# Modulated norm, windowed attention with sinks, causal convolution, gated output projection

A Trainium2 kernel in raw Bass, and a series of changes to it. Each change is traced through the code, then its result is given.

The kernel normalizes and modulates 1024 tokens, projects them with `w_in`, and keeps each fp32 operand of its projections as two parts in `h` and `wts` that three matmuls combine. Attention runs over eight blocks of 128 tokens in a software pipeline: in trip n the tensor engine transposes q and k of block n - 2 into `tr`, the scalar engine copies them to `qT` and `kT`, and the scores of the current and the previous block's keys are merged into `sel0` or `sel1`. For block n - 4 the probabilities are transposed through `tr` into `pcur`, Pool splits them into `pprev` and `pcur`, and `times_v` multiplies both with `v` into `pv`. Between these steps the vector engine works through the convolution, a few entries of `conv_order` at a time. Every engine has its own instruction stream, and counted semaphores, most with a prefix for the engine that raises them, order reads and writes between the streams.

## The inputs

The reference program's inputs, by name, type and shape:

~~~text
x: float32 [1, 1024, 1024]
c: float32 [1, 1024]
w_ada: float32 [1, 1024, 3072]
b_ada: float32 [1, 3072]
norm_w: float32 [1, 1024]
w_in: float32 [1, 1024, 2816]
q_norm_w: float32 [1, 64]
k_norm_w: float32 [1, 64]
sinks: float32 [1, 8]
conv_w: float32 [1, 31, 512]
conv_b: float32 [1, 512]
ln_w: float32 [1, 512]
ln_b: float32 [1, 512]
w_out: float32 [1, 1024, 1024]
~~~

## The kernel

This version passes the check below. Parts that the changes do not touch are left out, as marked.

~~~python
from contextlib import ExitStack
import numpy as np
import concourse.bass as bass
from concourse import mybir
F32 = mybir.dt.float32
F32R = mybir.dt.float32r
U8 = mybir.dt.uint8
ALU = mybir.AluOpType
ACT = mybir.ActivationFunctionType
AX = mybir.AxisListType
P = 128
D = 1024
S = 1024
HALF = 512
KT = D // P
NT = S // P
DH = 64
NH = 8
NKV = 2
GRP = NH // NKV
TAPS = 31
PAD = TAPS - 1
ZW = S + 32
NCT = 4
EPS = 1e-6
FILL = -1.0e38
U = 256
Q0, K0, GA0, A0, G0, GB0 = 0, 512, 768, 1280, 1792, 2304
def build(nc, x, c, w_ada, b_ada, norm_w, w_in, q_norm_w, k_norm_w, sinks,
          conv_w, conv_b, ln_w, ln_b, w_out, rope_rows, out):
    base = 16512
    def at(name, shape, dtype, offset):
        return nc.alloc_sbuf_tensor_at(name, [P] + shape, dtype, offset=base + offset)
    H_AT, W_AT, RAW_AT, XG_AT, C_AT, S_AT = 0, 65536, 131072, 143360, 176128, 201216
    Z_AT = W_AT
    h = at("h", [2, KT, S], F32R, H_AT)
    wts = at("wts", [4, 2, KT, U], F32R, W_AT)
    sel0 = at("sel0", [NH, P], F32, Z_AT)
    pcur = [at("pcur0", [GRP, P], F32, Z_AT + 4096), at("pcur1", [GRP, P], F32, XG_AT + 24576)]
    pprev = [at("pprev0", [GRP, P], F32, Z_AT + 6144), at("pprev1", [GRP, P], F32, XG_AT + 26624)]
    rot0 = at("rot0", [10 * DH], F32, Z_AT + 8192)
    rot1 = at("rot1", [10 * DH], F32, Z_AT + 10752)
    rot2 = at("rot2", [10 * DH], F32, Z_AT + 13312)
    lnA = at("lnA", [S], F32, Z_AT)
    lnB = at("lnB", [S], F32, Z_AT + 4096)
    vrows = at("vrows", [P], F32, Z_AT)
    cwrows = at("cwrows", [512], F32, Z_AT + 512)
    h32 = at("h32", [2, HALF], F32, Z_AT + 2560)
    junk = at("junk", [D], F32, Z_AT + 6656)
    ada_acc = at("ada_acc", [2, 2, 2, P], F32, Z_AT + 10752)
    vrows2 = at("vrows2", [P], F32, Z_AT + 14848)
    gacc = at("gacc", [D], F32, Z_AT + 10752)
    gdiag = at("gdiag", [NT, P], F32, Z_AT + 8192)
    raw = at("raw", [3, 1024], F32, RAW_AT)
    xs = at("xs", [NT, D], F32, XG_AT)
    att = at("att", [NCT, S], F32, XG_AT)
    gb = at("gb", [NCT, S], F32, XG_AT + 16384)
    sel1 = at("sel1", [NH, P], F32, XG_AT + 16384 + 12288)
# ... lines 59 to 107 left out
    C_C, C_NW, C_SH, C_SC, C_GT, C_CB, C_LW, C_LB = 0, 8, 16, 24, 32, 40, 44, 48
    with ExitStack() as ctx:
        def psum(name, shape):
            return ctx.enter_context(nc.psum_tensor(name, [P] + shape, F32))
        def sem(name):
            return ctx.enter_context(nc.semaphore(name))
# ... lines 114 to 117 left out
        s_vec, s_cw, s_bc = sem("s_vec"), sem("s_cw"), sem("s_bc")
        s_x = [sem(f"s_x{t}") for t in range(NT)]
        s_slab = [[sem(f"s_slab{i}{e}") for e in range(2)] for i in range(2)]
        s_raw = [sem(f"s_raw{i}") for i in range(3)]
        s_rope = sem("s_rope")
        s_xr = [sem(f"s_xr{t}") for t in range(NT)]
        s_out = sem("s_out")
        g_const, g_rsx, g_tab = sem("g_const"), sem("g_rsx"), sem("g_tab")
        g_rs, g_mask = sem("g_rs"), sem("g_mask")
        g_blk0, g_link = sem("g_blk0"), sem("g_link")
        d_ylo, d_fin = sem("d_ylo"), sem("d_fin")
        d_sum, g_rstd, d_gp = sem("d_sum"), sem("g_rstd"), sem("d_gp")
        p_rows, p_xT, p_ada, p_main = sem("p_rows"), sem("p_xT"), sem("p_ada"), sem("p_main")
        p_gcol, p_gbc, p_T, p_S, p_PT, p_PV = sem("p_gcol"), sem("p_gbc"), sem("p_T"), sem("p_S"), sem("p_PT"), sem("p_PV")
        p_mean, p_var, p_bc, p_out = sem("p_mean"), sem("p_var"), sem("p_bc"), sem("p_out")
        d_wlo = sem("d_wlo")
        a_cols, a_ssx, a_h32, a_hi, a_tanh = sem("a_cols"), sem("a_ssx"), sem("a_h32"), sem("a_hi"), sem("a_tanh")
        a_v, a_pt, a_exp, a_qT, a_sel = sem("a_v"), sem("a_pt"), sem("a_exp"), sem("a_qT"), sem("a_sel")
        a_pn, a_att, a_yhi, a_gbc, a_sq, a_ty = sem("a_pn"), sem("a_att"), sem("a_yhi"), sem("a_gbc"), sem("a_sq"), sem("a_ty")
        a_link, a_prod = sem("a_link"), sem("a_prod")
        g_add = [sem(f"g_add{i}") for i in range(18)]
        a_neg = sem("a_neg")
        d_cact, d_xn, d_ada, a_ab, d_hlo = sem("d_cact"), sem("d_xn"), sem("d_ada"), sem("a_ab"), sem("d_hlo")
        d_glu, d_conv, d_gcol, d_ss, d_rope = sem("d_glu"), sem("d_conv"), sem("d_gcol"), sem("d_ss"), sem("d_rope")
        d_prod = sem("d_prod")
        d_cp, d_nmx, d_rden, d_gate, d_ya = sem("d_cp"), sem("d_nmx"), sem("d_rden"), sem("d_gate"), sem("d_ya")
        d_gdiag, d_sq, d_dm, d_var, d_ldiag, d_e, d_v, d_yb, d_o, d_link = (
            sem("d_gdiag"), sem("d_sq"), sem("d_dm"), sem("d_var"), sem("d_ldiag"), sem("d_e"), sem("d_v"),
            sem("d_yb"), sem("d_o"), sem("d_link"))
        units = [(w_in, A0), (w_in, G0), (w_in, G0 + U), (w_in, A0 + U), (w_in, Q0), (w_in, Q0 + U), (w_in, K0),
                 (w_in, GB0), (w_in, GB0 + U), (w_in, GA0), (w_in, GA0 + U),
# ... lines 149 to 153 left out
        def slab_due(k):
            return 32 * (k // 4 + 1)
        def slab_of(k, ct):
            return slabs[k // 2 % 2][:, ct, :, k % 2 * P:(k % 2 + 1) * P]
        def sums_done(k, i):
            return 7 * k + i + 1
        EARLY = 4
# ... lines 161 to 175 left out
        ADDED = [i for i, (u, p) in enumerate(pieces) if u in (4, 5, 8, 9, 10, 11, 12, 13, 14)]
        LATER = [0, 1, 2, 3, 4, 5, 6, 7, 12, 13, 14, 15]
# ... lines 178 to 202 left out
        def whalf(i, part):
            u, p = pieces[i]
            if i < EARLY:
                return wts[:, slots[0]:slots[0] + 2, part, 2 * p:2 * p + 2, :]
            return wts[:, slots[u], part, 4 * p:4 * p + 4, :]
        def raw_half(i):
            src = raw[:, raw_at["w", i] % 3, :]
            if i < EARLY:
                return src.rearrange("p (e k n) -> p e k n", e=2, k=2)
            return src.rearrange("p (k n) -> p k n", k=4)
# ... lines 213 to 223 left out
        def conv_done(i, what, a=0):
            return conv_order.index((i, what, a)) + 1
        y_order = [(k, half) for first in (0, NCT) for half in range(2) for k in range(first, first + NCT)]
        def y_src(k, sl):
            return att[:, k, sl] if k < NCT else gb[:, k - NCT, sl]
# ... lines 229 to 232 left out
        def parted(ap):
            return ap.rearrange("p (m b) -> p b m", b=2)
        def z_parted(i, half):
            first = PAD // 2 + half * (HALF // 2)
            return z[:, i, :].rearrange("p (b m) -> p b m", b=2)[:, :, first:first + HALF // 2]
        def conv_half(i, half):
            return conv_out[i].rearrange("p (b m) -> p b m", b=2)[:, :, half * (HALF // 2):(half + 1) * (HALF // 2)]
        def swish_buffer(i, what):
            first = 0 if what == "tanh" else HALF
            return sq[1 + 2 * (i % 2)][:, first:first + HALF].rearrange("p (b m) -> p b m", b=2)
# ... lines 243 to 286 left out
            def load_rope(t):
                if t:
                    sp.wait_ge(g_tab, t)
                sp.dma_start(ropr[:, :], rope_rows[t * P:(t + 1) * P, :]).then_inc(s_rope, 16)
# ... lines 291 to 315 left out
        def _(gp):
            linked = [0]
            def link(ins):
                linked[0] += 1
                ins.then_inc(g_link, 1)
                gp.wait_ge(g_link, linked[0])
# ... lines 322 to 324 left out
            gp.affine_select(out=ident[:, :], in_=ones[:, :], compare_op=ALU.is_equal, fill=0.0,
                             base=0, pattern=[[-1, P]], channel_multiplier=1).then_inc(g_const, 1)
            link(gp.affine_select(out=junk[:, 0:P], in_=ones[:, :], compare_op=ALU.is_gt, fill=0.0,
                                  base=0, pattern=[[1, P]], channel_multiplier=-1))
            gp.tensor_copy(later[:, :], junk[:, 0:P]).then_inc(g_const, 1)
            def rms_x(t):
                gp.wait_ge(a_ssx, t + 1)
                link(gp.tensor_scalar(tiny[:, t:t + 1], ssx[:, t:t + 1], 1.0 / D, EPS, ALU.mult, ALU.add))
                gp.tensor_tensor(rsx[:, t:t + 1], tiny[:, t:t + 1], mhalf[:, t:t + 1], ALU.pow).then_inc(g_rsx, 1)
            def w_lo(i):
                u, p = pieces[i]
                gp.wait_ge(a_neg, ADDED.index(i) + 1)
                for to, src in piece_source(u, p, whalf(i, 1)):
                    gp.dma_start(to, src, accum_op=ALU.add).then_inc(g_add[ADDED.index(i)], 16)
# ... lines 339 to 347 left out
            def tables(t):
                gp.wait_ge(s_rope, 16 * (t + 1))
                if t >= 2:
                    gp.wait_ge(d_rope, t - 1)
                cc = ropr[:, 0:DH].unsqueeze(1).to_broadcast([P, NKV, DH])
                gp.tensor_tensor(tab[:, t % 2, 0, :, :], cc, wqk[:, :, :], ALU.mult)
                for lo, other in ((0, 32), (32, 0)):
                    ss = ropr[:, DH + lo:DH + lo + 32].unsqueeze(1).to_broadcast([P, NKV, 32])
                    last = gp.tensor_tensor(tab[:, t % 2, 1, :, lo:lo + 32], ss, wqk[:, :, other:other + 32], ALU.mult)
                last.then_inc(g_tab, 1)
# ... lines 358 to 362 left out
                link(gp.tensor_scalar(tiny[:, 0:10], ssq[:, :], 1.0 / DH, EPS, ALU.mult, ALU.add))
                gp.tensor_tensor(rsq[:, t % 4, :], tiny[:, 0:10], mhalf[:, :], ALU.pow).then_inc(g_rs, 1)
            def masks(b, g):
                gp.wait_ge(a_pt, 2 * b + g + 1)
                if b:
                    gp.affine_select(out=pprev[g][:, :, :], in_=pcur[g][:, :, :], compare_op=ALU.is_gt, fill=0.0,
                                     base=0, pattern=[[0, GRP], [-1, P]], channel_multiplier=1).then_inc(g_link, 1)
                    linked[0] += 1
                    gp.wait_ge(g_link, linked[0])
                gp.affine_select(out=pcur[g][:, :, :], in_=pcur[g][:, :, :], compare_op=ALU.is_ge, fill=0.0,
                                 base=0, pattern=[[0, GRP], [1, P]], channel_multiplier=-1).then_inc(g_mask, 1)
            tables(0)
            w_lo(10)
            w_lo(11)
            for n in range(12):
                b2, b4, t = n - 2, n - 4, n - 1
                if 0 <= b4 < NT:
                    masks(b4, 0)
                    masks(b4, 1)
                if n == 9:
                    w_lo(17)
                if 10 <= n:
                    w_lo(2 * n - 2)
                    w_lo(2 * n - 1)
                if 0 <= t < NT:
                    rms_qk(t)
                if b2 == 0:
                    gp.wait_ge(a_sel, 2)
                    gp.affine_select(out=sel0[:, :, :], in_=sel0[:, :, :], compare_op=ALU.is_ge, fill=FILL,
                                     base=0, pattern=[[0, NH], [-1, P]], channel_multiplier=1).then_inc(g_blk0, 1)
                if n + 1 < NT:
                    tables(n + 1)
# ... lines 395 to 406 left out
        def _(pe):
            pe.wait_ge(g_const, 4)
            pe.wait_ge(s_vec, 48)
            pe.transpose(pv[:, 0:40], vrows[0:40, :], ident[0:40, 0:40]).then_inc(p_rows, 1)
            def x_transposes(idx):
                half, k = idx // KT, idx % KT
# ... lines 413 to 419 left out
            def ada_bank(k):
                return pv if k % 2 == 0 else ps[:, 1, :]
            def keep_busy(o, n):
                for _ in range(n):
                    pe.matmul(o, ones[:, :], ones[:, :].unsqueeze(1).to_broadcast([P, o.shape[1] // P, P]), start=True, stop=True)
# ... lines 425 to 443 left out
            def three(out, hi_w, lo_w, hi_x, lo_x, first, last):
                pe.matmul(out, hi_w, hi_x, start=first, stop=False)
                pe.matmul(out, lo_w, hi_x, start=False, stop=False)
                return pe.matmul(out, hi_w, lo_x, start=False, stop=last)
            def channel_step(out, slot, col, half, k):
                sl = slice(half * HALF, (half + 1) * HALF)
                return three(out, wts[:, slot + 1, 0, k, col:col + P], wts[:, slot + 1, 1, k, col:col + P],
                             h[:, 0, k, sl], h[:, 1, k, sl], k == 0, k == KT - 1)
# ... lines 452 to 490 left out
            channel_tile(5, pv[:, :], 2, P, 0, each=lambda k: x_transposes(KT + k - 1) if k >= 1 else None)
            pe.wait_ge(a_tanh, 1)
            channel_tile(6, pm[:, 0, :], 1, 0, 1, each=lambda k: x_transposes(KT + k + 7) if k < 1 else None)
            pe.wait_ge(a_tanh, 2)
            channel_tile(7, pm[:, 1, :], 0, 0, 1)
            pe.wait_ge(d_glu, 1)
            channel_tile(8, pm[:, 2, :], 1, P, 1)
            pe.wait_ge(d_glu, 2)
            channel_tile(9, ps[:, 0, :], 0, P, 1)
            def bank(i):
                return pm[:, (i - 10) % 3, :]
            def wait_bank(i):
# ... lines 503 to 509 left out
                else:
                    pe.wait_ge(d_gate, j - 31)
            pe.wait_ge(a_tanh, 5)
            channel_tile(10, bank(10), 2, 0, 1)
            pe.wait_ge(d_glu, 3)
            channel_tile(11, bank(11), 2, P, 1)
            wait_split(pe, 3)
            for i in range(12, 16):
                if i == 12:
                    pe.wait_ge(a_tanh, 6)
                else:
                    wait_bank(i)
                channel_tile(i, bank(i), 0, (i - 12) // 2 * P, i % 2)
            pe.wait_ge(d_gp, KT)
            pe.wait_ge(a_h32, 16)
            for i in range(KT):
                last = pe.matmul(tr[:, 0, i:i + 1], gacc[:, i * P:(i + 1) * P], ones[:, 0:1], start=True, stop=True)
            last.then_inc(p_gcol, 1)
            def transpose_qk(b):
                pe.wait_ge(d_rope, b + 1)
                if b == 0:
                    pe.wait_ge(d_gcol, 1)
                else:
                    pe.wait_ge(a_qT, b)
                if b >= 2:
                    pe.wait_ge(a_pt, 2 * (b - 1))
                for j in range(GRP):
                    pe.transpose(tr[:, 0, j * P:(j + 1) * P], rot1[:, j * P:(j + 1) * P], ident[:, :])
                pe.transpose(tr[:, 1, 0:P], rot1[:, 512:640], ident[:, :]).then_inc(p_T, 1)
            def scores(b, jj):
                pe.wait_ge(a_qT, b + 1)
                if b == 0 and jj == 0:
                    pe.wait_ge(d_glu, 4)
                    pe.wait_ge(a_tanh, 3)
                if 2 * b + jj:
                    pe.wait_ge(a_sel, 2 * b + jj)
                if 2 * (b - 1) + jj > 0:
                    pe.wait_ge(d_cp, 2 * (b - 1) + jj)
                for jh in range(2):
                    for g in range(NKV):
                        lhs = qT[g * DH:(g + 1) * DH, 2 * jj + jh, :]
                        if b:
                            o, rhs = ps[:, g, jh * 256:(jh + 1) * 256], kT[g * DH:(g + 1) * DH, :, :]
                        else:
                            o, rhs = ps[:, g, jh * 256:jh * 256 + P], kT[g * DH:(g + 1) * DH, 0, :]
                        last = pe.matmul(o, lhs, rhs, start=True, stop=True)
                last.then_inc(p_S, 1)
            def transpose_p(b):
                pe.wait_ge(a_pn, b + 1)
                pe.wait_ge(a_qT, min(b + 2, NT))
                if b:
                    pe.wait_ge(a_pt, 2 * b)
                s = sel1 if b % 2 else sel0
                for g in range(NKV):
                    for j in range(GRP):
                        last = pe.transpose(tr[:, g, j * P:(j + 1) * P], s[:, (j // 2) * 4 + g * 2 + j % 2, :], ident[:, :])
                    last.then_inc(p_PT, 1)
            def times_v(b):
                pe.wait_ge(g_mask, 2 * b + 2)
                pe.wait_ge(a_v, b + 1)
                if b:
                    pe.wait_ge(a_att, b)
                else:
                    pe.wait_ge(a_tanh, 4)
                for g in range(NKV):
                    last = pe.matmul(pv[g * DH:(g + 1) * DH, :], v[:, b % 5, g * DH:(g + 1) * DH], pcur[g][:, :, :],
                                     start=True, stop=(b == 0))
                if b:
                    for g in range(NKV):
                        last = pe.matmul(pv[g * DH:(g + 1) * DH, :], v[:, (b - 1) % 5, g * DH:(g + 1) * DH],
                                         pprev[g][:, :, :], start=False, stop=True)
                last.then_inc(p_PV, 1)
            def attention_step(n, s):
                new, old = n - 2, n - 4
                if 0 <= old < NT:
                    if s == 0:
                        transpose_p(old)
                    if s == 6:
                        times_v(old)
                if 0 <= new < NT:
                    if s == 5:
                        transpose_qk(new)
                    if s == 8:
                        scores(new, 0)
                    if s == 12:
                        scores(new, 1)
            wait_split(pe, 4)
            wait_split(pe, 5)
            for t in range(NT):
                ts = slice(t * P, (t + 1) * P)
                for part in range(2):
                    i = 16 + 2 * t + part
                    for k in range(KT):
# ... lines 603 to 612 left out
                            w_hi, w_lo = wts[:, 1, 0, k, :], wts[:, 1, 1, k, :]
                        x_hi, x_lo = h[:, 0, k, ts], h[:, 1, k, ts]
                        pe.matmul(o, x_hi, w_hi, start=(k == 0), stop=False)
                        pe.matmul(o, x_hi, w_lo, start=False, stop=False)
                        last = pe.matmul(o, x_lo, w_hi, start=False, stop=(k == KT - 1))
                    last.then_inc(p_main, 1)
            def gate_row():
                pe.wait_ge(d_gdiag, 1)
                pe.wait_ge(a_pt, 2 * NT)
                for half in range(2):
                    last = pe.matmul(tr[:, half, :], ones[:, :], gdiag[:, 4 * half:4 * half + 4, :], start=True, stop=True)
                last.then_inc(p_gbc, 1)
            def ln_mean():
                pe.wait_ge(d_sum, 3)
                pe.wait_ge(d_cp, 14)
                for half in range(2):
                    last = pe.matmul(ps[:, half, :], ones[:, :], lnA[:, half * HALF:(half + 1) * HALF], start=True, stop=True)
                last.then_inc(p_mean, 1)
            def ln_var():
                pe.wait_ge(d_sq, NCT - 1)
                pe.wait_ge(a_att, NT)
                for t in range(NT):
                    last = pe.matmul(pv[:, t:t + 1], sq[0][:, t * P:(t + 1) * P], ones[:, 0:1], start=True, stop=True)
                last.then_inc(p_var, 1)
            def ln_scale():
                pe.wait_ge(d_ldiag, 1)
                for half in range(2):
                    last = pe.matmul(ps[:, half, :], ones[:, :], lnbuf[:, 0, half * HALF:(half + 1) * HALF],
                                     start=True, stop=True)
                last.then_inc(p_bc, 1)
# ... lines 643 to 679 left out
            def wait_y(k, half):
                pe.wait_ge(d_ylo, y_order.index((k, half)) + 1)
# ... lines 682 to 709 left out
        def _(act):
            linked = [0]
            def link(ins):
                linked[0] += 1
                ins.then_inc(a_link, 1)
                act.wait_ge(a_link, linked[0])
            for vec, n, k0 in ((norm_w, 8, 8), (b_ada, 24, 16)):
                act.dma_start(vrows[k0:k0 + n, :], vec[0].rearrange("(r p) -> r p", p=P)).then_inc(s_vec, 16)
            act.wait_ge(p_rows, 1)
            act.activation(cols[:, 0:40], pv[:, 0:40], ACT.Copy).then_inc(a_cols, 1)
            act.wait_ge(a_cols, 1)
            act.activation(cact[:, :], cols[:, C_C:C_C + KT], ACT.Tanh, scale=0.5).then_inc(a_cols, 1)
            def sum_x(t):
                act.wait_ge(s_x[t], 16)
                if t:
                    act.wait_ge(a_ssx, t)
                act.activation(junk[:, :], xs[:, t, :], ACT.Square, accum_out=ssx[:, t:t + 1]).then_inc(a_ssx, 1)
            def w_hi(i):
# ... lines 728 to 732 left out
                src = raw_half(i)
                act.activation(whalf(i, 0), src, ACT.Copy).then_inc(a_hi, 1)
                if i in ADDED:
                    act.activation(whalf(i, 1), src, ACT.Copy, scale=-1.0).then_inc(a_neg, 1)
            def factors(k):
                act.wait_ge(p_ada, k + 1)
# ... lines 739 to 743 left out
            def ada_products(k):
# ... lines 745 to 749 left out
                for ct in range(2):
                    act.activation(ada_acc[:, k % 2, ct, :, :], slab_of(k, ct), ACT.Copy,
                                   scale=cact[:, ct:ct + 1]).then_inc(a_prod, 1)
            def modulate(idx):
                k = idx % KT
# ... lines 755 to 782 left out
            for k in range(2, KT):
                modulate(k)
                if k == 2:
                    act.wait_ge(p_rows, 2)
                    act.activation(cw[:, :, :], pv[:, 64:192].rearrange("p (i t) -> p i t", t=32)[:, :, 0:TAPS], ACT.Copy,
                                   scale=0.5).then_inc(a_cols, 1)
                    act.activation(cols[:, 40:52], pv[:, 192:204], ACT.Copy).then_inc(a_cols, 1)
                if k in (3, 5):
                    w_hi((k + 1) // 2)
# ... lines 792 to 797 left out
            def tanh_g(i, half, src, use):
                act.wait_ge(p_main, use + 1)
                act.activation(z_parted(i, half), parted(src), ACT.Tanh, scale=0.5).then_inc(a_tanh, 1)
            tanh_g(0, 0, pm[:, 0, :], 0)
            tanh_g(1, 0, pm[:, 1, :], 1)
# ... lines 803 to 817 left out
            def bank(i):
                return pm[:, (i - 10) % 3, :]
            def squares_v(t):
                act.wait_ge(p_main, 16 + 2 * t + 2)
                if t:
                    act.wait_ge(d_rope, t)
                if t >= 5:
                    act.wait_ge(p_PV, t - 3)
                act.activation(rot2[:, 0:512], bank(16 + 2 * t), ACT.Square)
                act.activation(rot2[:, 512:640], bank(17 + 2 * t)[:, 0:P], ACT.Square)
                act.activation(v[:, t % 5, :], bank(17 + 2 * t)[:, P:2 * P], ACT.Copy, scale=0.5).then_inc(a_v, 1)
            def copy_pt(b, g):
                act.wait_ge(p_PT, 2 * b + g + 1)
                if b:
                    act.wait_ge(p_PV, b)
                act.activation(pcur[g][:, :, :], tr[:, g, :].rearrange("p (j n) -> p j n", j=GRP), ACT.Copy).then_inc(a_pt, 1)
            def exps(b, part):
                s = sel1 if b % 2 else sel0
                if part == 0:
                    act.wait_ge(d_nmx, b + 1)
                    if b:
                        act.wait_ge(d_rden, b)
                for i in range(4 * part, 4 * part + 4):
                    jj, g, jh = i // 4, i // 2 % 2, i % 2
                    head = g * GRP + 2 * jj + jh
                    act.activation(s[:, i, :], s[:, i, :], ACT.Exp, scale=rsq[:, b % 4, head:head + 1],
                                   bias=nmx[:, b % 2, i:i + 1], accum_out=psum_p[:, i:i + 1])
                if part == 1:
                    act.activation(esink[:, :], sdiff[:, :], ACT.Exp).then_inc(a_exp, 1)
            def copy_qk(b):
                act.wait_ge(p_T, b + 1)
                if b:
                    act.wait_ge(p_S, 2 * b)
                act.activation(qT[:, :, :], tr[:, 0, :].rearrange("p (j n) -> p j n", j=GRP), ACT.Copy)
                act.activation(kT[:, b % 2, :], tr[:, 1, 0:P], ACT.Copy).then_inc(a_qT, 1)
            def copy_scores(b, jj):
                s = sel1 if b % 2 else sel0
                act.wait_ge(p_S, 2 * b + jj + 1)
                if b >= 2 and jj == 0:
                    act.wait_ge(p_PT, 2 * (b - 2) + 2)
                src = ps[:, :, :].rearrange("p g (j s n) -> p (g j) s n", j=2, s=2)[:, :, b % 2, :]
                act.activation(s[:, 4 * jj:4 * jj + 4, :], src, ACT.Copy).then_inc(a_sel, 1)
            def normalize(b):
                s = sel1 if b % 2 else sel0
                act.wait_ge(d_rden, b + 1)
                for i in range(NH):
                    last = act.activation(s[:, i, :], s[:, i, :], ACT.Copy, scale=rden[:, i:i + 1])
                last.then_inc(a_pn, 1)
            def copy_att(b):
                act.wait_ge(p_PV, b + 1)
                act.activation(att[:, :, b * P:(b + 1) * P], pv[:, :].rearrange("p (j n) -> p j n", j=GRP),
                               ACT.Copy).then_inc(a_att, 1)
            def tanh_gate(m, half):
                i = 32 + 2 * m + half
                act.wait_ge(p_main, i + 1)
                if m < NCT:
                    if m == 0:
                        act.wait_ge(d_gcol, 1)
                    if m == 2:
                        act.wait_ge(p_PV, NT)
                    if m == 3:
                        act.wait_ge(p_PT, 16)
                    dst = gb[:, m, half * HALF:(half + 1) * HALF]
                else:
                    if m > NCT:
                        act.wait_ge(d_ya, 2 * (m - NCT - 1) + half + 1)
                    dst = obuf[:, half, :]
                act.activation(dst, bank(i), ACT.Tanh, scale=0.5).then_inc(a_tanh, 1)
            for n in range(16):
                t, b2, b3, b4 = n - 1, n - 2, n - 3, n - 4
                if 0 <= b4 < NT:
                    copy_pt(b4, 0)
                    copy_pt(b4, 1)
                if 8 < n < 15 and n != 11:
                    tanh_gate(n - 9, 1)
                if 0 <= t < NT:
                    squares_v(t)
                if 0 <= b3 < NT:
                    exps(b3, 0)
                if 0 <= b2 < NT:
                    copy_qk(b2)
                if 0 <= b3 < NT:
                    exps(b3, 1)
                if 0 <= b2 < NT:
                    copy_scores(b2, 0)
                if n == 7:
                    w_hi(14)
                if 0 <= b4 < NT:
                    copy_att(b4)
                if n == 11:
                    tanh_gate(2, 0)
                    tanh_gate(2, 1)
                if 0 <= b3 < NT:
                    normalize(b3)
                if 0 <= b2 < NT:
                    copy_scores(b2, 1)
                if n == 7:
                    w_hi(15)
# ... lines 916 to 934 left out
                if n == 14:
                    w_hi(25)
                    act.wait_ge(p_gbc, 1)
                    act.wait_ge(p_PV, NT)
                    act.activation(gbc[:, :].rearrange("p (a n) -> p a n", a=2), tr[:, :, :], ACT.Copy).then_inc(a_gbc, 1)
            def y_hi(k, half):
                sl = slice(half * HALF, (half + 1) * HALF)
# ... lines 942 to 945 left out
                act.wait_ge(p_main, 47 + half)
                act.activation(h[:, 0, k, sl], y_src(k, sl), ACT.Copy).then_inc(a_yhi, 1)
            def swish(i):
                half, ct = i // NCT, i % NCT
# ... lines 950 to 977 left out
        def _(dve):
            linked = [0]
            def link(ins):
                linked[0] += 1
                ins.then_inc(d_link, 1)
                dve.wait_ge(d_link, linked[0])
# ... lines 984 to 989 left out
            def normalize_x(t):
                dve.wait_ge(g_rsx, t + 1)
                dve.tensor_scalar(xs[:, t, :], xs[:, t, :], rsx[:, t:t + 1], None, ALU.mult).then_inc(d_xn, 1)
            def ada_sums(k, cts=range(2, KT)):
                for ct in cts:
# ... lines 995 to 997 left out
                    if ct < 4:
                        dve.wait_ge(a_prod, 2 * k + ct - 1)
                    else:
                        dve.wait_ge(d_ada, sums_done(k, ct - 4))
# ... lines 1002 to 1007 left out
            def split_h(idx):
                half, k = idx // KT, idx % KT
                sl = slice(half * HALF, (half + 1) * HALF)
                dve.wait_ge(a_h32, idx + 1)
                dve.tensor_tensor(h[:, 1, k, sl], h32[:, idx % 2, :], h[:, 0, k, sl].bitcast(F32),
                                  ALU.subtract).then_inc(d_hlo, 1)
            def weights_lo(i):
                dve.wait_ge(a_hi, i + 1)
                dve.tensor_tensor(whalf(i, 1), raw_half(i), whalf(i, 0).bitcast(F32), ALU.subtract).then_inc(d_wlo, 1)
# ... lines 1017 to 1060 left out
            def glu(i, half, src, use, n_tanh):
                dve.wait_ge(p_main, use + 1)
                dve.wait_ge(a_tanh, n_tanh)
                dve.scalar_tensor_tensor(out=z_parted(i, half), in0=z_parted(i, half), scalar=1.0, in1=parted(src),
                                         op0=ALU.add, op1=ALU.mult).then_inc(d_glu, 1)
            done = [0]
            def conv(n):
                for i, what, a in conv_order[done[0]:done[0] + n]:
                    even, odd = conv_out[i][:, 0:HALF], conv_out[i][:, HALF:S]
                    tmp, bias = conv_tmp[i], cols[:, C_CB + i:C_CB + i + 1]
                    if what == "even taps":
                        src, weight = z[:, i, a:a + HALF], cw[:, i, 2 * a:2 * a + 1]
                        if a == 0:
                            dve.wait_ge(d_link, pads)
                            dve.wait_ge(d_glu, (3, 4, 6, 8)[i])
                            if i:
                                dve.wait_ge(d_conv, conv_done(i - 1, "even tokens"))
                            ins = dve.tensor_scalar(even, src, weight, None, ALU.mult)
                        else:
                            dve.wait_ge(d_conv, conv_done(i, what, a - 1))
                            ins = dve.scalar_tensor_tensor(out=even, in0=src, scalar=weight, in1=even, op0=ALU.mult, op1=ALU.add)
                    elif what == "odd taps":
                        src, weight = z[:, i, zw + a:zw + a + HALF + 1], cw[:, i, 2 * a + 1:2 * a + 2]
                        if a == 0:
                            ins = dve.tensor_scalar(tmp, src, weight, None, ALU.mult)
                        else:
                            dve.wait_ge(d_conv, conv_done(i, what, a - 1))
                            ins = dve.scalar_tensor_tensor(out=tmp, in0=src, scalar=weight, in1=tmp, op0=ALU.mult, op1=ALU.add)
                    elif what == "both":
                        dve.wait_ge(d_conv, conv_done(i, "even taps", 15))
                        ins = dve.scalar_tensor_tensor(out=odd, in0=even, scalar=bias, in1=tmp[:, 1:HALF + 1],
                                                       op0=ALU.subtract, op1=ALU.add)
                    elif what == "even tokens":
                        dve.wait_ge(d_conv, conv_done(i, "both"))
                        ins = dve.scalar_tensor_tensor(out=even, in0=even, scalar=bias, in1=tmp[:, 0:HALF], op0=ALU.add, op1=ALU.add)
                    elif what == "fold":
                        ins = dve.tensor_tensor(z[:, i, 0:zw - 1], z[:, i, 0:zw - 1], z[:, i, zw:ZW - 1], ALU.add)
                    else:
                        src, weight = z[:, i, a:a + HALF], cws[:, i, a:a + 1] if a else cw[:, i, 0:1]
                        dve.wait_ge(d_conv, conv_done(i, what, a - 1) if a else conv_done(i, "fold"))
                        ins = dve.scalar_tensor_tensor(out=odd, in0=src, scalar=weight, in1=odd, op0=ALU.mult,
                                                       op1=ALU.add if a else ALU.subtract)
                    ins.then_inc(d_conv, 1)
                done[0] += n
# ... lines 1105 to 1129 left out
            dve.wait_ge(p_gcol, 1)
            dve.tensor_tensor(gcol[:, :], tr[:, 0, 0:KT], cols[:, C_GT:C_GT + KT], ALU.add).then_inc(d_gcol, 1)
            def bank(i):
                return pm[:, (i - 10) % 3, :]
            def sum_squares(t):
                dve.wait_ge(a_v, t + 1)
                if t:
                    dve.wait_ge(g_rs, t)
                dve.tensor_reduce(ssq[:, :], rot2[:, :].rearrange("p (h d) -> p h d", d=DH), AX.X, ALU.add).then_inc(d_ss, 1)
# ... lines 1139 to 1153 left out
            def rope_sums(t):
                dve.wait_ge(d_prod, t + 1)
                if t:
                    dve.wait_ge(p_T, t)
                q0, q2 = (r[:, 0:512].rearrange("p (g j d) -> p g j d", g=NKV, d=DH) for r in (rot0, rot2))
                dve.tensor_tensor(rot1[:, 0:512].rearrange("p (j g d) -> p g j d", g=NKV, d=DH), q0, q2, ALU.add)
                link(dve.tensor_tensor(rot0[:, 512:640], rot0[:, 512:640], rot2[:, 512:640], ALU.add))
            def rope_scale(t):
                dve.wait_ge(g_rs, t + 1)
                dve.tensor_tensor(rot1[:, 512:640].rearrange("p (h d) -> p h d", d=DH),
                                  rot0[:, 512:640].rearrange("p (h d) -> p h d", d=DH),
                                  rsq[:, t % 4, NH:NH + NKV].unsqueeze(2).to_broadcast([P, NKV, DH]),
                                  ALU.mult).then_inc(d_rope, 1)
            def previous_keys(b, jj):
                s = sel1 if b % 2 else sel0
                dve.wait_ge(a_sel, 2 * b + jj + 1)
                src = ps[:, :, :].rearrange("p g (j s n) -> p (g j) s n", j=2, s=2)[:, :, 1 - b % 2, :]
                dve.copy_predicated(s[:, 4 * jj:4 * jj + 4, :], later[:, :].unsqueeze(1).to_broadcast([P, 4, P]),
                                    src).then_inc(d_cp, 1)
            def row_max(b):
                s = sel1 if b % 2 else sel0
                if b == 0:
                    dve.wait_ge(g_blk0, 1)
                else:
                    dve.wait_ge(d_cp, 2 * b)
                if b:
                    dve.wait_ge(a_exp, b)
# ... lines 1181 to 1185 left out
                dve.tensor_tensor(sdiff[:, :].rearrange("p (jj g jh) -> p jj g jh", jj=2, g=NKV), m,
                                  snk[:, :].rearrange("p (g jj jh) -> p jj g jh", g=NKV, jj=2), ALU.add).then_inc(d_nmx, 1)
            def denominators(b):
                dve.wait_ge(a_exp, b + 1)
                if b:
                    dve.wait_ge(a_pn, b)
                link(dve.tensor_tensor(psum_p[:, :], psum_p[:, :], esink[:, :], ALU.add))
                dve.reciprocal(rden[:, :], psum_p[:, :]).then_inc(d_rden, 1)
            def gate(m, half):
                i = 32 + 2 * m + half
                sl = slice(half * HALF, (half + 1) * HALF)
                dve.wait_ge(a_tanh, 8 + 2 * m + half + 1)
                dst = gb[:, m, sl] if m < NCT else obuf[:, half, :]
                dve.scalar_tensor_tensor(out=dst, in0=dst, scalar=1.0, in1=bank(i), op0=ALU.add,
                                         op1=ALU.mult).then_inc(d_gate, 1)
                if m >= NCT:
                    j = m - NCT
                    dve.wait_ge(d_gate, 2 * m + half + 1)
                    dve.wait_ge(a_att, NT)
                    dve.tensor_tensor(att[:, j, sl], att[:, j, sl], obuf[:, half, :], ALU.mult).then_inc(d_ya, 1)
            def channel_sum(i):
                dve.wait_ge(d_conv, conv_done(i, "summed taps", 15))
                if i == 1:
                    dve.wait_ge(p_PV, NT)
                else:
                    dve.wait_ge(d_sum, i - 1)
# ... lines 1212 to 1224 left out
            def variances():
                dve.wait_ge(p_var, 1)
                dve.tensor_copy(ssx[:, :], pv[:, 0:NT]).then_inc(d_var, 1)
            def scale_diagonal():
                dve.wait_ge(g_rstd, 1)
                dve.tensor_tensor(lnbuf[:, 0, 0:S].rearrange("p (t n) -> p t n", t=NT),
                                  ident[:, :].unsqueeze(1).to_broadcast([P, NT, P]),
                                  rsx[:, :].unsqueeze(2).to_broadcast([P, NT, P]), ALU.mult).then_inc(d_ldiag, 1)
            for n in range(16):
# ... lines 1234 to 1236 left out
                if n == 11:
                    dve.wait_ge(g_mask, 2 * NT)
                    conv(5)
                    gate(2, 0)
# ... lines 1241 to 1245 left out
                if 0 <= t < NT:
                    sum_squares(t)
                    rope_products(t)
                    conv(2)
                    rope_sums(t)
                    conv(1)
                    rope_scale(t)
                if n == 9:
                    conv(9)
                if n == 10:
                    dve.wait_ge(g_mask, 2 * NT - 2)
                    conv(4)
                if 0 <= b3 < NT:
                    denominators(b3)
                    if n > 3:
                        conv(2)
                if n == 10:
                    conv(9)
                if n == 11:
                    conv(12)
                    channel_sum(1)
                if 0 <= b2 < NT:
                    if b2:
                        previous_keys(b2, 0)
                    if n == 7:
                        weights_lo(14)
                        conv(2)
                    else:
                        conv(5 if n == 3 else 4)
                    if b2:
                        previous_keys(b2, 1)
                    if n == 7:
                        weights_lo(15)
                    row_max(b2)
                if n == 1:
                    conv(4)
                if 8 <= n < 15 and n != 10:
                    if n == 12:
                        conv(len(conv_order) - done[0] - 5)
                        channel_sum(2)
                    if n == 14:
# ... lines 1287 to 1289 left out
                if n == 11:
                    conv(8)
                if n == 12:
                    conv(5)
                    channel_sum(3)
                    dve.wait_ge(p_PT, 16)
                    dve.wait_ge(p_T, NT)
                    dve.tensor_tensor(gdiag[:, :, :], ident[:, :].unsqueeze(1).to_broadcast([P, KT, P]),
                                      gcol[:, :].unsqueeze(2).to_broadcast([P, KT, P]), ALU.mult).then_inc(d_gdiag, 1)
            def normed(i):
                half, ct = i // NCT, i % NCT
                e = conv_half(ct, half)
                dve.tensor_tensor(e, e, ps[:, :, half * (HALF // 2):(half + 1) * (HALF // 2)], ALU.mult).then_inc(d_e, 1)
            def swish(i):
                half, ct = i // NCT, i % NCT
# ... lines 1305 to 1310 left out
            def y_lo(k, half):
                dve.wait_ge(a_yhi, y_order.index((k, half)) + 1)
                sl = slice(half * HALF, (half + 1) * HALF)
                dve.tensor_tensor(h[:, 1, k, sl], y_src(k, sl), h[:, 0, k, sl].bitcast(F32), ALU.subtract).then_inc(d_ylo, 1)
# ... lines 1315 to 1354 left out
def rope_table():
    inv = (10000.0 ** (-np.arange(0, DH, 2) / DH)).astype(np.float32)
    ang = np.arange(S, dtype=np.float32)[:, None] * inv[None, :]
    co, si = np.cos(ang), np.sin(ang)
    return np.ascontiguousarray(np.concatenate([co, co, -si, si], axis=1).astype(np.float32))
_INS = ["x", "c", "w_ada", "b_ada", "norm_w", "w_in", "q_norm_w", "k_norm_w", "sinks", "conv_w", "conv_b",
        "ln_w", "ln_b", "w_out"]
def kernel(**inputs):
# ... lines 1363 to 1367 left out
    args = [nc.dram_tensor(n, a.shape, mybir.dt.from_np(a.dtype), kind="ExternalInput").ap() for n, a in arrays.items()]
    args.append(nc.dram_tensor("out_0", (1, S, D), F32, kind="ExternalOutput").ap())
# ... lines 1370 to 1372 left out
~~~

## The check

Each version is built for the chip and then run in the instruction-level simulator with its race detector on. The run must end, and the outputs must be finite and agree with the reference within bounds. A version can fail by a data race (a PSUM bank conflict among them), a semaphore race, a deadlock, NaN or inf, wrong values, a read of memory that it has not written, or a refusal by the build. The simulator fills memory that was never written with NaN and refuses most reads of bytes that still belong to an earlier tile.

## Change 1, to the kernel above

~~~diff
--- before.py
+++ after.py
@@ -41,6 +41,7 @@
     rot0 = at("rot0", [10 * DH], F32, Z_AT + 8192)
     rot1 = at("rot1", [10 * DH], F32, Z_AT + 10752)
     rot2 = at("rot2", [10 * DH], F32, Z_AT + 13312)
+    vmix = at("vmix", [P], F32, Z_AT + 15872)
     lnA = at("lnA", [S], F32, Z_AT)
     lnB = at("lnB", [S], F32, Z_AT + 4096)
     vrows = at("vrows", [P], F32, Z_AT)
@@ -369,14 +370,23 @@
                                      base=0, pattern=[[0, GRP], [-1, P]], channel_multiplier=1).then_inc(g_link, 1)
                     linked[0] += 1
                     gp.wait_ge(g_link, linked[0])
-                gp.affine_select(out=pcur[g][:, :, :], in_=pcur[g][:, :, :], compare_op=ALU.is_ge, fill=0.0,
-                                 base=0, pattern=[[0, GRP], [1, P]], channel_multiplier=-1).then_inc(g_mask, 1)
+                gp.affine_select(out=pcur[g][:, :, 64:P], in_=pcur[g][:, :, 64:P], compare_op=ALU.is_ge, fill=0.0,
+                                 base=64, pattern=[[0, GRP], [1, 64]], channel_multiplier=-1)
+                gp.affine_select(out=pcur[g][0:64, :, 0:64], in_=pcur[g][0:64, :, 0:64], compare_op=ALU.is_ge, fill=0.0,
+                                 base=0, pattern=[[0, GRP], [1, 64]], channel_multiplier=-1).then_inc(g_mask, 1)
+            def mixed_values(b):
+                gp.wait_ge(p_PV, b)
+                gp.wait_ge(a_v, b + 1)
+                gp.tensor_copy(vmix[0:64, :], v[0:64, b % 5, :])
+                gp.tensor_copy(vmix[64:P, :], v[64:P, (b - 1) % 5, :])
             tables(0)
             w_lo(10)
             w_lo(11)
             for n in range(12):
                 b2, b4, t = n - 2, n - 4, n - 1
                 if 0 <= b4 < NT:
+                    if b4:
+                        mixed_values(b4)
                     masks(b4, 0)
                     masks(b4, 1)
                 if n == 9:
@@ -571,13 +581,19 @@
                     pe.wait_ge(a_att, b)
                 else:
                     pe.wait_ge(a_tanh, 4)
-                for g in range(NKV):
-                    last = pe.matmul(pv[g * DH:(g + 1) * DH, :], v[:, b % 5, g * DH:(g + 1) * DH], pcur[g][:, :, :],
-                                     start=True, stop=(b == 0))
+                def out(g, half):
+                    return pv[g * DH:(g + 1) * DH, :].rearrange("p (j n) -> p j n", j=GRP)[:, :, half * 64:(half + 1) * 64]
+                for half in range(2):
+                    for g in range(NKV):
+                        rows = vmix[:, g * DH:(g + 1) * DH] if b and half == 0 else v[:, b % 5, g * DH:(g + 1) * DH]
+                        last = pe.matmul(out(g, half), rows, pcur[g][:, :, half * 64:(half + 1) * 64],
+                                         start=True, stop=(b == 0))
                 if b:
                     for g in range(NKV):
-                        last = pe.matmul(pv[g * DH:(g + 1) * DH, :], v[:, (b - 1) % 5, g * DH:(g + 1) * DH],
-                                         pprev[g][:, :, :], start=False, stop=True)
+                        for half in range(2):
+                            toks = slice(half * 64, (half + 1) * 64)
+                            last = pe.matmul(out(g, half), v[toks, (b - 1) % 5, g * DH:(g + 1) * DH],
+                                             pprev[g][toks, :, toks], start=False, stop=True)
                 last.then_inc(p_PV, 1)
             def attention_step(n, s):
                 new, old = n - 2, n - 4
~~~

Pool now masks `pcur` in two blocks and fills `vmix` with `v` rows of the current and previous blocks, and `times_v` multiplies in 64-token halves. Two things are to be checked: whether the `pprev` matmuls in `times_v` add to the sums that both halves' matmuls left in `pv`, and whether the waits on `g_mask` ensure that `vmix` is complete before the tensor engine reads it.

All four `pcur` matmuls in `times_v` carry `start=True`. By the PSUM page of the Trainium skill such a matmul clears the written bits of its whole bank on its quadrants. Half 1 thus clears half 0's bits, and the `pprev` matmul overwrites half 0. `masks(b, 1)` follows the copies on Pool, an instruction completes when all eight cores are done, and each core works in order, so `g_mask` 2b + 2 covers `vmix`.

The third place is Pool itself. The last `gp.tensor_tensor` of `tables(5)`, issued in trip n = 4, reads 128 partitions, and core 4 has 64 to 79. Core k serves the k-th sixteen partitions of an instruction, so `gp.tensor_copy(vmix[64:P, :], v[64:P, (b - 1) % 5, :])` gives 64 to 79 to core 0, which goes on without core 4.

At b = 1 the copies wait for `p_PV` 1 from `times_v(0)` and `a_v` 2 from `squares_v(1)`. Neither needs `tables(5)` finished, so two cores reach one slice unordered. `times_v(1)` waits for `g_mask` 4, raised after these copies, so this race comes before the lost sum.

Verdict: it fails with a data race.

Result: the version failed with a data race.

~~~text
RaceCondition: Serialization hazard (Pool instruction with Q7 core 4 reading SBUF partitions 64-79 then Pool instruction with Q7 core 0 reading SBUF partitions 64-79): the earlier instruction is Pool instruction #63 and engine Pool is only synchronized with Pool instructions through #60 when the current instruction issues; two Q7 cores both reading, or both writing, the same 16 SBUF partitions at the same time can corrupt data and hang the Pool engine (seen on trn2 hardware). Make the Pool engine wait for the earlier instruction's completion before it issues the current one.
Earlier instruction:
I-413 :  PL TensorTensor out=[dt.float32@tab_85_set+416:[[512, 128], [64, 2], [1, 32]]] in=[dt.float32@ropr_84_set+96:[[128, 128], [0, 2], [1, 32]], dt.float32@wqk_94_set:[[128, 128], [64, 2], [1, 32]]] op=AluOpType.mult  update:S[g_tab]++1
[cut]
~~~

## Change 2, to the kernel above

~~~diff
--- before.py
+++ after.py
@@ -1257,7 +1257,7 @@
                     conv(4)
                 if 0 <= b3 < NT:
                     denominators(b3)
-                    if n > 3:
+                    if b2 >= NT:
                         conv(2)
                 if n == 10:
                     conv(9)
@@ -1269,9 +1269,9 @@
                         previous_keys(b2, 0)
                     if n == 7:
                         weights_lo(14)
-                        conv(2)
+                        conv(4)
                     else:
-                        conv(5 if n == 3 else 4)
+                        conv((4, 5, 6)[min(n, 4) - 2])
                     if b2:
                         previous_keys(b2, 1)
                     if n == 7:
~~~

The two `conv` steps after `denominators` move, while blocks still have scores to process, into the `conv` call between the two `previous_keys` calls. Two things are to be checked: whether the `conv` counts still run every entry of `conv_order` once and before the `channel_sum` that waits for it, and whether each moved step still has its `d_conv` and `d_glu` waits satisfied by instructions issued ahead of it.

`denominators(b3)` runs for n = 3 to 10, so `if n > 3` gave `conv(2)` at n = 4 to 10. `b2 >= NT` keeps it at n = 10 alone, which takes two steps from each of n = 4 to 9. `(4, 5, 6)[min(n, 4) - 2]` gives 4 at n = 2, 5 at n = 3 and 6 instead of 4 at n = 4, 5, 6, 8 and 9; n = 7 goes from 2 to 4. Each trip gets its two steps back, so `done[0]` ends every trip unchanged. `channel_sum(1)` at n = 11 and `len(conv_order) - done[0] - 5` at n = 12 see the same counts.

A moved step goes later, past `previous_keys(b2, 0)` and, at n = 7, `weights_lo(14)`. Its `d_conv` and `d_glu` counts are raised by `conv` and `glu` on this same engine, and whatever stood ahead of it still does.

`previous_keys(b2, 0)`, now earlier, waits for `a_sel` from `copy_scores`, which waits for `p_S` and `p_PT`. `scores` and `transpose_p` wait for attention counts and, at block 0, `d_glu` and `a_tanh`. No `d_conv` count is among them, so no circle forms.

Verdict: it passes the check.

Result: the version passed the check.

## Change 3, to the kernel above

~~~diff
--- before.py
+++ after.py
@@ -369,8 +369,10 @@
                                      base=0, pattern=[[0, GRP], [-1, P]], channel_multiplier=1).then_inc(g_link, 1)
                     linked[0] += 1
                     gp.wait_ge(g_link, linked[0])
-                gp.affine_select(out=pcur[g][:, :, :], in_=pcur[g][:, :, :], compare_op=ALU.is_ge, fill=0.0,
-                                 base=0, pattern=[[0, GRP], [1, P]], channel_multiplier=-1).then_inc(g_mask, 1)
+                gp.affine_select(out=pcur[g][:, :, 64:P], in_=pcur[g][:, :, 64:P], compare_op=ALU.is_ge, fill=0.0,
+                                 base=64, pattern=[[0, GRP], [1, 64]], channel_multiplier=-1)
+                gp.affine_select(out=pcur[g][0:64, :, 0:64], in_=pcur[g][0:64, :, 0:64], compare_op=ALU.is_ge, fill=0.0,
+                                 base=0, pattern=[[0, GRP], [1, 64]], channel_multiplier=-1).then_inc(g_mask, 1)
             tables(0)
             w_lo(10)
             w_lo(11)
~~~

The single Pool mask over `pcur[g]` becomes two smaller masks, one over columns 64 to 127 and one over the upper left 64 by 64 block. Two things are to be checked: whether every element of `pcur[g][64:P, :, 0:64]` has the value `times_v` needs when it multiplies by the current block's `v`, and whether the `g_mask` increment on the second mask covers the first.

`previous_keys` copies the previous block's scores into `s` wherever `later` is set, that is, where the key index exceeds the query index. After the transpose `pcur[g]` has keys on partitions and queries on columns. The removed mask kept elements with query minus key at least 0. In `pcur[g][64:P, :, 0:64]` every key is 64 or more and every query 63 or less, so all of these belong to the previous block and were all zeroed.

The new masks cover columns `64:P` and the block `[0:64, :, 0:64]`; neither reaches that quarter. `times_v` still multiplies `pcur[g][:, :, :]` by `v[:, b % 5, g * DH:(g + 1) * DH]`. At b = 0 the quarter is zero through `FILL`. From b = 1 on, probabilities of 64 previous keys also weight the current block's rows, on top of the proper `pprev` product.

Both masks start at partition 0, a Pool instruction completes when all eight cores are done, and each core takes its shares in order. The `g_mask` increment therefore covers the first mask. The order holds, and the first 64 queries of blocks 1 to 7 come out wrong.

Verdict: it gives wrong values.

Result: the version gave wrong values.

~~~text
output 0 (1, 1024, 1024): relative error 1.323e-01 (under 2e-2 is asked for); farthest at (0, 824, 601): -227.4392547607422 for -113.89571380615234
~~~

## Change 4, to the kernel above

~~~diff
--- before.py
+++ after.py
@@ -41,6 +41,7 @@
     rot0 = at("rot0", [10 * DH], F32, Z_AT + 8192)
     rot1 = at("rot1", [10 * DH], F32, Z_AT + 10752)
     rot2 = at("rot2", [10 * DH], F32, Z_AT + 13312)
+    vmix = at("vmix", [P], F32, Z_AT + 15872)
     lnA = at("lnA", [S], F32, Z_AT)
     lnB = at("lnB", [S], F32, Z_AT + 4096)
     vrows = at("vrows", [P], F32, Z_AT)
@@ -134,7 +135,7 @@
         a_cols, a_ssx, a_h32, a_hi, a_tanh = sem("a_cols"), sem("a_ssx"), sem("a_h32"), sem("a_hi"), sem("a_tanh")
         a_v, a_pt, a_exp, a_qT, a_sel = sem("a_v"), sem("a_pt"), sem("a_exp"), sem("a_qT"), sem("a_sel")
         a_pn, a_att, a_yhi, a_gbc, a_sq, a_ty = sem("a_pn"), sem("a_att"), sem("a_yhi"), sem("a_gbc"), sem("a_sq"), sem("a_ty")
-        a_link, a_prod = sem("a_link"), sem("a_prod")
+        a_link, a_prod, a_mix = sem("a_link"), sem("a_prod"), sem("a_mix")
         g_add = [sem(f"g_add{i}") for i in range(18)]
         a_neg = sem("a_neg")
         d_cact, d_xn, d_ada, a_ab, d_hlo = sem("d_cact"), sem("d_xn"), sem("d_ada"), sem("a_ab"), sem("d_hlo")
@@ -369,8 +370,10 @@
                                      base=0, pattern=[[0, GRP], [-1, P]], channel_multiplier=1).then_inc(g_link, 1)
                     linked[0] += 1
                     gp.wait_ge(g_link, linked[0])
-                gp.affine_select(out=pcur[g][:, :, :], in_=pcur[g][:, :, :], compare_op=ALU.is_ge, fill=0.0,
-                                 base=0, pattern=[[0, GRP], [1, P]], channel_multiplier=-1).then_inc(g_mask, 1)
+                gp.affine_select(out=pcur[g][:, :, 64:P], in_=pcur[g][:, :, 64:P], compare_op=ALU.is_ge, fill=0.0,
+                                 base=64, pattern=[[0, GRP], [1, 64]], channel_multiplier=-1)
+                gp.affine_select(out=pcur[g][0:64, :, 0:64], in_=pcur[g][0:64, :, 0:64], compare_op=ALU.is_ge, fill=0.0,
+                                 base=0, pattern=[[0, GRP], [1, 64]], channel_multiplier=-1).then_inc(g_mask, 1)
             tables(0)
             w_lo(10)
             w_lo(11)
@@ -568,16 +571,23 @@
                 pe.wait_ge(g_mask, 2 * b + 2)
                 pe.wait_ge(a_v, b + 1)
                 if b:
+                    pe.wait_ge(a_mix, b)
                     pe.wait_ge(a_att, b)
                 else:
                     pe.wait_ge(a_tanh, 4)
-                for g in range(NKV):
-                    last = pe.matmul(pv[g * DH:(g + 1) * DH, :], v[:, b % 5, g * DH:(g + 1) * DH], pcur[g][:, :, :],
-                                     start=True, stop=(b == 0))
+                def out(g, half):
+                    return pv[g * DH:(g + 1) * DH, :].rearrange("p (j n) -> p j n", j=GRP)[:, :, half * 64:(half + 1) * 64]
+                for half in range(2):
+                    for g in range(NKV):
+                        rows = vmix[:, g * DH:(g + 1) * DH] if b and half == 0 else v[:, b % 5, g * DH:(g + 1) * DH]
+                        last = pe.matmul(out(g, half), rows, pcur[g][:, :, half * 64:(half + 1) * 64],
+                                         start=(half == 0), stop=(b == 0 and half == 1))
                 if b:
                     for g in range(NKV):
-                        last = pe.matmul(pv[g * DH:(g + 1) * DH, :], v[:, (b - 1) % 5, g * DH:(g + 1) * DH],
-                                         pprev[g][:, :, :], start=False, stop=True)
+                        for half in range(2):
+                            toks = slice(half * 64, (half + 1) * 64)
+                            last = pe.matmul(out(g, half), v[toks, (b - 1) % 5, g * DH:(g + 1) * DH],
+                                             pprev[g][toks, :, toks], start=False, stop=(half == 1))
                 last.then_inc(p_PV, 1)
             def attention_step(n, s):
                 new, old = n - 2, n - 4
@@ -831,6 +841,11 @@
                 if b:
                     act.wait_ge(p_PV, b)
                 act.activation(pcur[g][:, :, :], tr[:, g, :].rearrange("p (j n) -> p j n", j=GRP), ACT.Copy).then_inc(a_pt, 1)
+            def mixed_values(b):
+                act.wait_ge(p_PV, b)
+                act.wait_ge(a_v, b + 1)
+                act.activation(vmix[0:64, :], v[0:64, b % 5, :], ACT.Copy)
+                act.activation(vmix[64:P, :], v[64:P, (b - 1) % 5, :], ACT.Copy).then_inc(a_mix, 1)
             def exps(b, part):
                 s = sel1 if b % 2 else sel0
                 if part == 0:
@@ -888,6 +903,8 @@
                 if 0 <= b4 < NT:
                     copy_pt(b4, 0)
                     copy_pt(b4, 1)
+                    if b4:
+                        mixed_values(b4)
                 if 8 < n < 15 and n != 11:
                     tanh_gate(n - 9, 1)
                 if 0 <= t < NT:
~~~

The scalar engine now fills `vmix` from two blocks' `v` rows and signals `a_mix`, Pool masks `pcur` in two blocks, and `times_v` multiplies in 64-token halves. Two things are to be checked: whether the start flags in `times_v` make each half of `pv` overwrite once and then accumulate, and whether `a_mix` and `p_PV` order each write of `vmix` against its reads.

`times_v` loops `half` outside `g` with `start=(half == 0)`. The half 0 matmul clears the written bits of its bank on its quadrants and sets its own columns. Half 1 finds its columns clear and overwrites them, and the `pprev` matmuls with `start=False` add to both. `mixed_values(b)` waits for `p_PV` b, raised by the last matmul of `times_v(b - 1)`, before it writes `vmix`. Its second activation, on a strict FIFO queue, raises `a_mix` to b, for which `times_v(b)` waits. Both places hold.

The `pprev` loop decides. At b = 1 and g = 0, `toks` is first `0:64` and then `64:P`, so `v[toks, ...]` and `pprev[g][toks, :, toks]` start at partition 0 and then at 64: two row tiles. Both outputs lie on partitions 0 to 63 of the one bank of `pv`, 4 x 64 = 256 columns each.

The PSUM page of the Trainium skill says that different row tiles cannot access one bank at the same time and that software must order them. Tiles run concurrently, and every wait of `times_v` stands ahead of this loop. The two writes are unordered and collide.

Verdict: it fails with a data race.

Result: the version failed with a data race.

~~~text
PsumBankConflict: PSUM bank conflict (core 0): PE WRITE(pv) and the earlier PE WRITE(pv) both use PSUM bank 7, partitions 0-31, and nothing orders them: the earlier instruction is PE instruction #815 and engine PE is only synchronized with PE instructions through #787. PSUM collision: two Tensor Engine matmuls from different row tiles (stationary operands at SBUF partitions 0 and 64, tiling mode 64x64) write the same PSUM bank quadrant (partitions 0-63 and 0-63) without ordering. The PE array runs different row tiles of one tiling mode concurrently; on trn2 this is NRT error 1004 (PSUM_COLLISION) at 4 or more fp32 columns per matmul and silently wrong sums at 1-2 columns. Order the two with a semaphore wait, or put them on different banks. (neuron-cc's scheduler fences such pairs, in a pass concourse does not run; Tile serializes the accesses to each PSUM bank.)
[cut]
~~~

## Change 5, to the kernel above

~~~diff
--- before.py
+++ after.py
@@ -619,6 +619,7 @@
             def gate_row():
                 pe.wait_ge(d_gdiag, 1)
                 pe.wait_ge(a_pt, 2 * NT)
+                pe.wait_ge(a_att, NT)
                 for half in range(2):
                     last = pe.matmul(tr[:, half, :], ones[:, :], gdiag[:, 4 * half:4 * half + 4, :], start=True, stop=True)
                 last.then_inc(p_gbc, 1)
~~~

`gate_row` on the tensor engine gains a wait for `a_att` to reach `NT` before its matmuls into `tr`. Two things are to be checked: whether the scalar engine can finish the last `copy_att` without anything the tensor engine issues after `gate_row`, and whether `times_v` for the last block is issued ahead of `gate_row`.

`gate_row` already waits for `a_pt` to reach 2 * NT = 16, the increment of `copy_pt(7, 1)` in the scalar engine's trip n = 11. In that trip t = 10, b3 = 8 and b2 = 9 are out of range, `n != 11` excludes the first `tanh_gate`, and the `w_hi` call ahead needs n = 7. `copy_att(7)` is therefore the next thing issued there, and its one wait is `p_PV` 8. `copy_att` raises `a_att` once for each of eight blocks, so it reaches `NT`.

`p_PV` rises once per `times_v`, so 8 includes `times_v(7)` from `attention_step(11, 6)`. The first wait of `gate_row` is `d_gdiag` 1. The vector engine raises it in trip n = 12, behind `channel_sum(1)` of trip n = 11, which holds its stream at `dve.wait_ge(p_PV, NT)`.

Once `gate_row` is past `d_gdiag`, `p_PV` stands at 8, so `times_v(7)` was issued ahead of it and has completed. The added wait is reached only then and needs only `copy_att(7)`, whose wait is already met. No circle closes.

Verdict: it passes the check.

Result: the version passed the check.
